# A change to a kernel

A Trainium2 kernel in Tile. Each change is traced through the code before it is run; then its result is given, and at the end why.

## The inputs

From the reference program:

~~~python
D_MODEL = 1024
BATCH = 1
SEQ = 2048
DEPTH = 1
MEM_LEN = 256
RMS_EPS = 1e-6
RW_HEADS = 8
RW_HEAD_DIM = 64
RW_WIDTH = RW_HEADS * RW_HEAD_DIM
DECAY_LORA = 64
AAA_LORA = 64
LNX_EPS = 64e-5
L2_EPS = 1e-12
SW_HEADS = 8
SW_KV_HEADS = 2
SW_GROUP = SW_HEADS // SW_KV_HEADS
SW_HEAD_DIM = 64
SW_WIDTH = SW_HEADS * SW_HEAD_DIM
SW_KV_WIDTH = SW_KV_HEADS * SW_HEAD_DIM
WINDOW = 128
BLOCK = 128
ROPE_THETA = 10000.0
NEG_INF = -1e30
X_HEADS = 4
X_HEAD_DIM = 128
X_WIDTH = X_HEADS * X_HEAD_DIM
N_BRANCHES = 3
IN_SPLITS = (RW_WIDTH, RW_WIDTH, RW_WIDTH, DECAY_LORA, AAA_LORA, RW_WIDTH,
             SW_WIDTH, SW_KV_WIDTH, SW_KV_WIDTH, SW_WIDTH,
             X_WIDTH, X_WIDTH,
             N_BRANCHES * D_MODEL)
IN_WIDTH = sum(IN_SPLITS)
kernel_name = 'hybrid_rwkv7_swa_sink_memxattn_gated'
~~~

The reference program's inputs, by name, type and shape:

~~~text
x: float32 [1, 2048, 1024]
mem: float32 [1, 256, 1024]
positions: int32 [1, 2048]
norm_g: float32 [1, 1024]
mem_norm_g: float32 [1, 1024]
w_in: float32 [1, 1024, 7552]
mu_rkv: float32 [1, 3, 512]
mu_wa: float32 [1, 2, 64]
w0: float32 [1, 512]
w2: float32 [1, 64, 512]
a0: float32 [1, 512]
a2: float32 [1, 64, 512]
k_k: float32 [1, 512]
k_a: float32 [1, 512]
r_k: float32 [1, 8, 64]
lnx_g: float32 [1, 512]
lnx_b: float32 [1, 512]
q_norm_g: float32 [1, 64]
k_norm_g: float32 [1, 64]
sinks: float32 [1, 8]
xq_norm_g: float32 [1, 128]
xk_norm_g: float32 [1, 128]
w_mem_kv: float32 [1, 1024, 1024]
w_proj_a: float32 [1, 512, 1024]
w_proj_b: float32 [1, 512, 1024]
w_proj_c: float32 [1, 512, 1024]
w_out: float32 [1, 1024, 1024]
~~~

## The kernel

This version passes the check below. Parts that the changes do not touch are left out, as marked.

~~~python
import math
from contextlib import ExitStack
import numpy as np
import concourse.bass as bass
import concourse.tile as tile
from concourse import mybir
F32 = mybir.dt.float32
F32R = mybir.dt.float32r
BF16 = mybir.dt.bfloat16
I32 = mybir.dt.int32
AF = mybir.ActivationFunctionType
ALU = mybir.AluOpType
AX = mybir.AxisListType
PSUM = bass.MemoryType.PSUM
T, D, M = 2048, 1024, 256
# ... lines 16 to 21 stand in the diff
DEC = 0.5 * math.exp(-0.5)
B_R, B_K, B_V, B_WA, B_ZA, B_Q, B_SK, B_SV, B_ZB, B_XQ, B_ZC, B_G = 0, 4, 8, 12, 13, 17, 21, 22, 23, 27, 31, 35
PV = {}
_n = 0
for _name, _w in (("norm_g", 8), ("mem_norm_g", 8), ("mu_r", 4), ("mu_k", 4), ("mu_v", 4), ("mu_wa", 1),
                  ("w0", 4), ("a0", 4), ("k_k", 4), ("k_a", 4), ("r_k", 4), ("lnx_g", 4), ("lnx_b", 4),
                  ("q_g", 1), ("k_g", 1), ("xq_g", 1), ("xk_g", 1)):
    PV[_name] = (_n, _w)
    _n += _w
NPV = _n
LAT = {"PE": 200, "DVE": 45, "ACT": 35, "POOL": 80, "SP": 30}
NAMES = {mybir.EngineType.PE: "PE", mybir.EngineType.DVE: "DVE", mybir.EngineType.Activation: "ACT",
         mybir.EngineType.Pool: "POOL", mybir.EngineType.SP: "SP"}
class Step:
    def __init__(self, ins, masks):
        self.ins, self.eng = ins, NAMES[ins.engine]
# ... lines 38 to 44 stand in the diff
        return isinstance(self.ins, mybir.InstDMA)
    @staticmethod
    def region(ap, masks):
        t, dims = ap.tensor, tuple(tuple(d) for d in ap.ap)
        if not hasattr(t, "source_name"):
            return None
        if t._space != bass.MemoryType.SB:
            return t.name, 1, 1, dims, t._space == PSUM, ap.dtype
        row = math.prod(list(t.shape)[1:])
        key = dims, ap.offset, row
        if key not in masks:
# ... lines 56 to 58 left out
                if st:
                    m = sum(m << st * i for i in range(n)) if st * n < 4096 else -1
            masks[key] = sum(1 << q for q in range(p // 32, (p + dims[0][1] - 1) // 32 + 1)), m
        return (t.name, *masks[key], dims, False, ap.dtype)
    def n(self, r):
        return math.prod(d[1] for d in r[3][1:])
    def cost_PE(self):
        out, mov, w = self.writes[0], *self.reads[:2]
        n = self.n(out)
# ... lines 68 to 89 stand in the diff
        two = len(self.reads) > 1
        self.dur = (1300 if n > 256 else 900 if n > 64 else 450 + 150 * n) if two else 180 + 0.8 * n
        self.busy = self.dur + 80
    def cost_SP(self):
        self.dur, self.busy = 2200, 420
def steps(instructions, manual, ahead=1000):
    out, masks, seen, byname, opener = [], {}, {}, {}, {}
    for ins in instructions:
        if isinstance(ins, mybir.BassTilePoolBoundary):
            continue
        s = Step(ins, masks)
        for rs, w in ((s.reads, False), (s.writes, True)):
            for name, parts, words, _, psum, _ in rs:
                s.before |= {q for q, w2, p2, m2 in seen.get(name, ()) if (w or w2 or psum) and q is not s and p2 & parts and m2 & words}
        for name, parts, words, *_ in s.reads:
            seen.setdefault(name, []).append((s, False, parts, words))
        for name, parts, words, *_ in s.writes:
            old = seen.setdefault(name, [])
            old[:] = [x for x in old if x[0] is s or x[2] & ~parts or x[3] & ~words] + [(s, True, parts, words)]
        s.before |= {byname[x] for x in manual.get(ins.name, ())}
        s.before |= {opener.setdefault(r[0], s) for r in s.writes + s.reads} - {s}
        for b in s.before:
            b.after.append(s)
        byname[ins.name] = s
        s.rank = len(out)
        if any(r[0].startswith("whl") and (s.bytes or r[5] == F32R) for r in s.writes):
            s.rank = max(s.rank - ahead, min(s.rank, 15))
        if s.eng != "PE" and any(r[4] for r in s.reads):
            s.rank -= 600
        if s.eng == "DVE" and s.writes and s.writes[0][0].startswith(("ibc", "Yi")):
            s.rank += 500
        out.append(s)
    return out
class Tag:
    def __init__(self, bufs):
        self.free, self.queue = [None] * bufs, []
def lay_out(tc, todo):
    metas = {tag: meta.bufs for p in tc.info.pools if p.space != bass.MemoryType.DRAM for tag, meta in p.tag_meta.items()}
    source = {t.name: t.source_name for t in tc.info.tiles}
# ... lines 129 to 134 stand in the diff
            if source[r[0]] in tags and r[0] not in opened:
                opened.add(r[0])
                s.opens.append(r[0])
                tags[source[r[0]]].queue.append(r[0])
    left = {name: len(u) for name, u in users.items()}
    heads = {tag: 0 for tag in tags}
    clock = {e: 0.0 for e in NAMES.values()}
    ready, parked = {e: {} for e in clock}, set()
    orders = {e: [] for e in clock}
    missing = {s: len(s.before) for s in todo}
    def seen_by(s, b):
        if b.eng == s.eng:
# ... lines 147 to 153 stand in the diff
                return None
# ... lines 155 to 160 stand in the diff
        if at is None:
            parked.add(s)
            ready[s.eng].pop(s, None)
        else:
            parked.discard(s)
            ready[s.eng][s] = max([at] + [seen_by(s, b) for b in s.before])
    last = {name: {} for name in users}
    for s in todo:
        if not missing[s]:
            offer(s)
    tile, fp32, wires = (128, 128), False, 0
    for _ in todo:
        best = None
        for e, rs in ready.items():
            if rs:
                at = max(clock[e], min(rs.values()))
                if best is None or at < best[0]:
                    best = at, e
        at, e = best
# ... lines 180 to 186 stand in the diff
            if s.dense and fp32:
                clock[e] += 95
            elif s.tile != tile and s.tile[1] < 128:
                clock[e] += 49
            tile, fp32 = s.tile, not s.dense
        else:
            clock[e] = at + s.busy
        s.end = at + s.dur
        if s.bytes:
            wires = s.end = max(wires, s.end) + s.bytes / 330
        del ready[e][s]
        orders[e].append(s)
        again = set()
        for name in s.opens:
# ... lines 201 to 203 left out
            again.add(tag)
        for name in {r[0] for r in s.reads + s.writes}:
            if e not in last[name] or last[name][e].end < s.end:
                last[name][e] = s
            left[name] -= 1
            if not left[name] and source[name] in tags:
                tags[source[name]].free.append(name)
                again.add(source[name])
        for a in s.after:
            missing[a] -= 1
            if not missing[a]:
                offer(a)
        if again:
# ... lines 217 to 224 stand in the diff
            tc.add_manual_dep(b.ins, a.ins.name, how, reason="order")
def build(tc, A, nsb=4):
    nc = tc.nc
    es = ExitStack()
    V, S, G, PE = nc.vector, nc.scalar, nc.gpsimd, nc.tensor
    def pool(name, bufs, **kw):
# ... lines 231 to 237 stand in the diff
    gp_ = pool("gp", NG)
    bp = pool("bp", 1)
    cp = pool("cp", 1)
    xp = pool("xp", 1)
    def g2(dt=F32, shape=(128, TB)):
        return gp_.tile(list(shape), dt, name="g2")
    ps = pool("ps", 1, space=PSUM)
    def mm_ps():
        return ps.tile([128, 512], F32, name="mm", bufs=2)
    def rw_ps():
        return ps.tile([128, 512], F32, name="rw", bufs=2)
    def s_ps():
        return ps.tile([128, 512], F32, name="as_", bufs=2)
    def o_ps():
        return ps.tile([128, 512], F32, name="oo", bufs=1)
    manual = {}
    def behind(later, earlier, done=False):
        manual.setdefault(later.ins.name, []).append(earlier.ins.name)
        tc.add_manual_dep(later.ins, earlier.ins.name, mybir.DependencyInfo(
            mybir.DependencyClass.Sync if done else mybir.DependencyClass.NoSync, mybir.DependencyReason.DATA), reason="order")
    def const(name, shape, src=None):
        t = (bp if name == "ident" else fp if name == "eye32" else cp).tile(shape, F32, name="c_" + name)
        nc.sync.dma_start(t, A[name] if src is None else src)
# ... lines 261 to 266 left out
    ident = const("ident", [128, 128])
# ... lines 268 to 274 left out
                xt = g2() if h else rp.tile([128, TB], F32, name="rt", bufs=NRT)
# ... lines 276 to 278 left out
    bones = const("bones", [128, 2])
# ... lines 280 to 283 left out
    def pcol(name, i=0):
        o, w = PV[name]
        return pv[:, o + i:o + i + 1]
# ... lines 287 to 295 left out
    def dcol(name, i=0):
        return dv[:, DV[name][0] + i:DV[name][0] + i + 1]
# ... lines 298 to 309 left out
    def rpow(out, in_, add, scale=1.0):
# ... lines 311 to 316 left out
    dp = pool("dp", 1, space=bass.MemoryType.DRAM)
    kept = {}
    def wblock(src, key=None):
        w = wp.tile([128, 2, 512], F32R, name="whl")
        if key in kept:
            nc.sync.dma_start(w.bitcast(F32), kept[key])
            return w[:, 0], w[:, 1]
        raw = wp.tile([128, 512], F32, name="whl")
        nc.sync.dma_start(raw, src)
        S.activation(w[:, 0], raw, AF.Copy)
        V.tensor_tensor(w[:, 1], raw, w[:, 0].bitcast(F32), op=ALU.subtract)
        if key is not None and nsb > 1:
            kept[key] = dp.tile([128, 2, 512], F32, name=f"k{len(kept)}")
            nc.sync.dma_start(kept[key], w.bitcast(F32))
        return w[:, 0], w[:, 1]
    def wtiles(src, k, key=None):
        for b in range(2):
            hi, lo = (t.rearrange("p (k c) -> p k c", k=k // 2) for t in wblock(src[:, b * 512:(b + 1) * 512], key and key + (b,)))
# ... lines 335 to 342 left out
    def norm_T(src_rows, ntile, g, hi, lo, ahead=None):
# ... lines 344 to 352 left out
        for h in range(0, ntile, 2):
            xs = ahead[h // 2] if ahead else load(h)
            for i, xt in zip((h, h + 1), xs):
                for u in range(2):
                    sq = rp.tile([128, 512], BF16, name="ibc", bufs=2)
                    if ahead and u:
                        V.tensor_tensor_reduce(sq, xt[u], xt[u], 1.0, 0.0, ALU.mult, ALU.add, ss[:, i, u:u + 1])
                    else:
                        S.activation(sq, xt[u], AF.Square, accum_out=ss[:, i, u:u + 1])
            V.tensor_tensor(rs[:, h:h + 2], ss[:, h:h + 2, 0], ss[:, h:h + 2, 1], op=ALU.add)
            rpow(rs[:, h:h + 2], rs[:, h:h + 2], EPS, 1.0 / D)
            for i, xt in zip((h, h + 1), xs):
                for u in range(2):
                    V.tensor_scalar(xt[u], xt[u], rs[:, i:i + 1], None, op0=ALU.mult)
            for k in range(0, 8, 2):
                pt = (s_ps if ahead and k % 4 else rw_ps)().rearrange("p (k t) -> p k t", k=2)
                for kk in range(2):
                    for i, xt in enumerate(xs):
                        PE.transpose(pt[:, kk, i * 128:(i + 1) * 128], xt[k // 4][:, (k + kk) % 4 * 128:(k + kk) % 4 * 128 + 128], ident)
                for kk in range(2):
                    o = slice(h * 128, (h + 2) * 128)
                    a, b = (t[(k + kk) // 2][:, (k + kk) % 2, o] if isinstance(t, list) else t[:, k + kk, o] for t in (hi, lo))
                    S.activation(a, pt[:, kk, :256], AF.Copy, scale=g[:, k + kk:k + kk + 1])
                    V.scalar_tensor_tensor(b, pt[:, kk, :256], g[:, k + kk:k + kk + 1], a.bitcast(F32), op0=ALU.mult, op1=ALU.subtract)
    def proj(blk, hT, n=TB):
        o = mm_ps()
        gemm3(o[:, :n], [(w, (hT[0][:, k, :n], hT[1][:, k, :n])) for k, w in enumerate(wtiles(A["w_in"][blk], 8, ("in", blk)))])
        return o
    def tok_stat(sq, nh, ntile, out):
# ... lines 382 to 387 stand in the diff
        w = 128 // nh
        rep = tmp()[:, :ntile * 128]
        V.tensor_copy(rep.rearrange("p (a b) -> p a b", b=w), st[:, :ntile * nh].unsqueeze(2).to_broadcast([128, ntile * nh, w]))
        for i in range(ntile):
            PE.transpose(out[:, i * 128:(i + 1) * 128], rep[:, i * 128:(i + 1) * 128], ident)
    cosT = bp.tile([128, TB], F32, name="cosT")
    sinT = bp.tile([128, TB], F32, name="sinT")
    def rope_tables(b):
        TWO_PI = 2 * math.pi
        parts, rest = [], TWO_PI
        for _ in range(3):
            m, e = math.frexp(rest)
            q = math.ldexp(math.floor(m * 512), e - 9)
            parts.append(q)
            rest -= q
        parts.append(float(np.float32(rest)))
        if True:
            o = slice(b * TB, (b + 1) * TB)
            pi = g2(I32)
            nc.sync.dma_start(pi, A["positions"][:, o].to_broadcast([128, TB]))
            an = g2()
            V.tensor_copy(an, pi)
            V.tensor_scalar(an, an, ropec[:, 0:1], None, op0=ALU.mult)
            ni = g2(I32)
# ... lines 412 to 414 left out
            for c in parts:
                V.scalar_tensor_tensor(an, nf, -c, an, op0=ALU.mult, op1=ALU.add)
            nj = g2(I32)
            V.tensor_scalar(nj, an, 1.0 / TWO_PI, None, op0=ALU.mult)
            V.tensor_copy(nf, nj)
            for c in parts:
                V.scalar_tensor_tensor(an, nf, -c, an, op0=ALU.mult, op1=ALU.add)
            V.tensor_scalar(an, an, math.pi, -math.pi, op0=ALU.min, op1=ALU.max)
            S.activation(nf, an, AF.Sin)
            V.tensor_scalar(sinT, nf, ropec[:, 1:2], None, op0=ALU.mult)
            S.activation(nf, an, AF.Sin, scale=0.5)
            V.tensor_tensor(nf, nf, nf, op=ALU.mult)
            V.tensor_scalar(cosT, nf, -2.0, 1.0, op0=ALU.mult, op1=ALU.add)
    HALVES = [(i + 16) % 32 for i in range(32)]
    def rope(out, u):
        sh = g2()
        V.stream_shuffle(sh, u, HALVES)
        V.tensor_tensor(u, u, cosT, op=ALU.mult)
        V.tensor_tensor(sh, sh, sinT, op=ALU.mult)
        V.tensor_tensor(out, u, sh, op=ALU.add)
    Kd = [dp.tile([128, 2, M], F32, name=f"mk{h}") for h in range(4)]
    Vd = dp.tile([128, 2, 512], F32, name="mv")
    def hT_tiles():
        return (hp.tile([128, 8, TB], F32R, name="hH"), hp.tile([128, 8, TB], F32R, name="hL"))
    def mem_norm():
# ... lines 440 to 445 stand in the diff
            o = mm_ps()[:, :M]
            gemm3(o, [(w, (mT[0][k], mT[1][k])) for k, w in enumerate(wtiles(A["w_mk"][h], 8))])
            sq = g2()[:, :M]
            S.activation(sq, o, AF.Square)
            kg = g2()[:, :M]
            S.activation(kg, o, AF.Copy, scale=dcol("xg"))
            kgs[h] = sq, kg
        def stats(h):
            st = s_ps()
            tok_stat(kgs[h][0], 1, 2, st)
            rs = xp.tile([128, 8], F32, name="st8", bufs=2)
# ... lines 457 to 459 left out
        def scaled(h):
# ... lines 461 to 464 left out
            km = rp.tile([128, 2, M], F32R, name="km", bufs=2)
            S.activation(km[:, 0], kg, AF.Copy)
            V.tensor_tensor(km[:, 1], kg, km[:, 0].bitcast(F32), op=ALU.subtract)
            nc.sync.dma_start(Kd[h], km.bitcast(F32))
        o = [o_ps(), s_ps()]
        for h in range(6):
# ... lines 471 to 480 left out
            for k in range(4 * h - 16, 4 * h - 12):
                wh, wl = wblock(A["w_mv"][k])
# ... lines 483 to 493 left out
    G.memset(carry[0], 0.0)
    Sst = bp.tile([128, 4, 64], F32, name="Sst")
    G.memset(Sst, 0.0)
    Pt = cp.tile([128, NC_, 65], F32, name="Pt")
    G.memset(Pt, 1.0)
    def chunks(t):
        return t.rearrange("p (c t) -> p c t", t=C)
    def shift(o, blk, mu, omu, sb, tag, bufs=1):
        t = rp.tile([128, TB], F32, name=tag, bufs=bufs)
        S.activation(t, o, AF.Copy, scale=omu)
        V.scalar_tensor_tensor(t[:, 1:], o[:, :TB - 1], mu, t[:, 1:], op0=ALU.mult, op1=ALU.add)
        V.scalar_tensor_tensor(t[:, 0:1], carry[sb % 2][:, blk:blk + 1], mu, t[:, 0:1], op0=ALU.mult, op1=ALU.add)
        V.tensor_copy(carry[1 - sb % 2][:, blk:blk + 1], o[:, TB - 1:TB])
        return t
    def tmp(tag="rt", bufs=NRT):
        return rp.tile([128, TB], F32, name=tag, bufs=bufs)
    EV, OD = slice(0, 64), slice(64, 128)
    pend = []
    def rwkv_prep(p, i, Z, sb, hT, lwla, group):
        def big(name):
            if not i:
                return rp.tile([128, NC_, 128], F32, name=name)
            t = wp.tile([128, NC_, 128], F32, name="whl")
            G.memset(t[:, 0, 0:1], 0.0)
# ... lines 518 to 532 stand in the diff
        S.activation(ta, pa, AF.Tanh, scale=0.5, bias=dcol("ha0", p))
        V.tensor_scalar(th, th, 1.0, None, op0=ALU.add)
        cum = tmp()
        V.tensor_tensor_scan(cum, smask, th, 0.0, ALU.mult, ALU.add)
        S.activation(Pt[:, :, 1:], chunks(cum), AF.Exp, scale=-DEC)
        Pl = xp.tile([128, NC_], F32, name="Pl", bufs=4)
        S.activation(Pl, Pt[:, :, C], AF.Copy)
        iP = tmp()
        S.activation(iP, cum, AF.Exp, scale=DEC)
        while pend:
# ... lines 543 to 545 left out
        S.activation(sq, k, AF.Square, scale=pcol("k_k", p))
        st = rw_ps()
        tok_stat(sq, 2, 4, st)
        rs = xp.tile([128, 8], F32, name="st8", bufs=2)
        V.tensor_scalar(rs, st[:, :8], 1e-24, None, op0=ALU.max)
        V.reciprocal(rs, rs)
        rs2 = rw_ps()
        bcast_T(rs2, rs, 2, 4)
        kkh = tmp()
        V.tensor_scalar(kkh, k, dcol("hk_k", p), None, op0=ALU.mult)
        t1 = tmp()
        V.tensor_tensor(chunks(t1), chunks(kkh), Pt[:, :, :C], op=ALU.mult)
        for Q, h in ((QE, EV), (QO, OD)):
            V.scalar_tensor_tensor(Q[h, :, :C], chunks(t1)[h], -2.0, chunks(rs2)[h], op0=ALU.mult, op1=ALU.mult)
        t2 = tmp()
        V.scalar_tensor_tensor(t2, ta, 1.0, kkh, op0=ALU.add, op1=ALU.mult)
        for s, h in ((0, EV), (1, OD)):
            V.tensor_tensor(bk[h, :, s], chunks(t2)[h], chunks(iP)[h], op=ALU.mult)
        f = tmp()
        S.activation(f, ta, AF.Identity, scale=dcol("hk_a", p), bias=dcol("ohk_a", p))
        V.tensor_tensor(k, k, f, op=ALU.mult)
        for s, h in ((1, EV), (0, OD)):
            V.tensor_tensor(bk[h, :, s], chunks(k)[h], chunks(iP)[h], op=ALU.mult)
        rpj = proj(B_R + p, hT)
# ... lines 570 to 577 stand in the diff
            for c in range(4):
                for (Q, h, oh), g in zip(two, gs):
                    PE.matmul(g[:, c], BK[h, c0 + c], Q[h, c0 + c], start=True, stop=True)
            for (Q, h, oh), g in zip(two, gs):
                V.tensor_tensor(AB[h, c0:c0 + 4], g[h], gmask[h].unsqueeze(1).to_broadcast([64, 4, 128]), op=ALU.mult)
                V.tensor_tensor(Q[oh, c0:c0 + 4], g[oh], gmask[oh].unsqueeze(1).to_broadcast([64, 4, 128]), op=ALU.mult)
        Nc = rp.tile([128, NC_, 32], F32, name="Nc")
        for q in range(4):
            qs = slice(32 * q, 32 * q + 32)
            S.activation(Nc[qs], AB[qs, :, 32 * (q % 2):32 * (q % 2) + 32], AF.Copy)
        yield 6.862
        Y = rp.tile([128, NC_, 32], F32, name="Yi")
        V.tensor_copy(Y, eye32.unsqueeze(1).to_broadcast([128, NC_, 32]))
        for s in range(31):
            n = 31 - s
            bc = rp.tile([128, NC_, 32], F32, name="ibc", bufs=2)
            V.stream_shuffle(bc[:, :, :n], Nc[:, :, s + 1:], [s] * 32)
            V.tensor_tensor(bc[:, :, :n], bc[:, :, :n], Y[:, :, s:s + 1].to_broadcast([128, NC_, n]), op=ALU.mult)
            V.tensor_tensor(Y[:, :, s + 1:], Y[:, :, s + 1:], bc[:, :, :n], op=ALU.add)
        yield 18.909
        X = rp.tile([128, NC_, 32], F32, name="ibc", bufs=2)
        V.transpose(X.rearrange("p a b -> p (a b)"), Y.rearrange("p a b -> p (a b)"))
        for q in range(4):
            qs = slice(32 * q, 32 * q + 32)
# ... lines 602 to 613 stand in the diff
        halves = [(slice(b, b + 32), slice(b + 32, b + 64)) for b in (0, 64)]
        for c in range(NC_):
            for u, l in halves:
# ... lines 617 to 628 stand in the diff
        Zc = Z[:, i].rearrange("p e (c o) v -> p e c o v", o=2)
        for o, h in enumerate((EV, OD)):
            S.activation(Zc[OD, 0, :, o], pv_[h, :, 0], AF.Copy)
            S.activation(Zc[EV, 1, :, o], pv_[h, :, 1], AF.Copy)
        for c in range(NC_):
            for u, l in halves:
                PE.matmul(po[u, c], R[l, c], Y[l, c], start=True, stop=True)
        for u, l in halves:
            S.activation(AB[u, :, 32:64], po[u, :NC_], AF.Copy)
# ... lines 638 to 644 stand in the diff
        HH = [(i, e, h, g) for i, g in enumerate(group) for e, h in ((0, EV), (1, OD))]
        ycs = []
        def burst(ms, prev=None, after=()):
            for m in ms:
                for u in after:
                    behind(m, u, True)
                if prev:
                    behind(m, prev)
                after, prev = (), m
            return prev
        def yslot(i, c, e):
            return yps[OD if (c + e) % 2 else EV, i, c % per // 2, e]
        def from_u(c):
            return [PE.matmul(yslot(i, c, e), g[2][h, c, C:], Z[h, i, e, c], start=False, stop=i == n - 1 and c % per == per - 1) for i, e, h, g in HH]
        upds = []
        for c in range(NC_):
            if c % per == 0:
                yps = ps.tile([128, n, per // 2, 2, C], F32, name="yps", bufs=1)
            pw = rw_ps()[:, :n * C].rearrange("p (i t) -> p i t", i=n)
            prev = burst([PE.matmul(pw[h, i], g[1][e][:, c, :C], Z[:, i, e, c], start=True, stop=True) for i, e, h, g in HH], None, upds)
            burst([PE.matmul(yslot(i, c, e), g[1][e][:, c, C:], Z[:, i, e, c], start=i == 0 and c % per == 0, stop=False) for i, e, h, g in HH], prev)
            W = rp.tile([128, n, C], F32, name="W", bufs=1)
            V.tensor_copy(W, pw)
            SP = rp.tile([128, n, C], F32, name="SP", bufs=1)
            for i, e, h, g in HH:
                S.activation(SP[h, i], Z[h, i, e, c], AF.Copy, scale=g[4][h, c:c + 1])
            pu = rw_ps()[:, :n * C].rearrange("p (i t) -> p i t", i=n)
            prev = burst([PE.matmul(pu[h, i], g[2][h, c, :C], W[h, i], start=True, stop=True) for i, e, h, g in HH])
            if c % per:
                prev = burst(from_u(c - 1), prev)
# ... lines 675 to 681 stand in the diff
            if c % per == per - 1:
                burst(from_u(c), prev, upds[:1])
                mean = xp.tile([128, 8], F32, name="st8", bufs=2)
                V.tensor_reduce(mean, yps.rearrange("p i t e v -> p (i t e) v"), axis=AX.X, op=ALU.add)
                V.tensor_scalar(mean, mean, 1.0 / C, None, op0=ALU.mult)
                for i in range(n):
                    if c < per:
                        ycs.append(tmp())
                    V.tensor_tensor(chunks(ycs[i])[:, c // per * per:(c // per + 1) * per], yps[:, i].rearrange("p t e v -> p (t e) v"),
                                    mean[:, i * per:(i + 1) * per].unsqueeze(2).to_broadcast([128, per, C]), op=ALU.subtract)
        for (p, _, _, _, _, yt), yc in zip(group, ycs):
            ysq = tmp()
            S.activation(ysq, yc, AF.Square)
            var = xp.tile([128, 8], F32, name="var", bufs=2)
            V.tensor_reduce(var, chunks(ysq), axis=AX.X, op=ALU.add)
            rpow(var, var, 64e-5, 1.0 / C)
            z = silu2(B_ZA + p, hT)
            def rest(p=p, yt=yt, yc=yc, var=var, z=z):
                V.tensor_tensor(chunks(yc), chunks(yc), var.unsqueeze(2).to_broadcast([128, NC_, C]), op=ALU.mult)
                pt = rw_ps()
                for i in range(4):
                    PE.transpose(pt[:, i * 128:(i + 1) * 128], yc[:, i * 128:(i + 1) * 128], ident)
                yn = tmp()
                S.activation(yn[EV], pt[EV], AF.Identity, scale=dcol("hlnx_g", p)[EV], bias=dcol("hlnx_b", p)[EV])
                yo, po_ = (t.rearrange("p (i a t) -> p i a t", a=2, t=C) for t in (yn[OD], pt[OD]))
# ... lines 707 to 716 left out
        S.activation(t, o, AF.Tanh, scale=0.5)
        V.scalar_tensor_tensor(t, t, 1.0, o, op0=ALU.add, op1=ALU.mult)
# ... lines 719 to 723 left out
        V.tensor_tensor(b, y, a.bitcast(F32), op=ALU.subtract)
        yh.append(a)
        yl.append(b)
    def cross_head(h, sb, hT, yh, yl):
# ... lines 728 to 734 left out
        V.tensor_tensor(ql, o, qh.bitcast(F32), op=ALU.subtract)
# ... lines 736 to 745 left out
        for t2 in range(2):
            sp = s_ps().rearrange("p (a m) -> p a m", a=2)
            for i in range(2):
                tk = slice((2 * t2 + i) * 128, (2 * t2 + i + 1) * 128)
# ... lines 750 to 779 left out
        V.tensor_tensor(z, oo, z, op=ALU.mult)
# ... lines 781 to 795 left out
        S.activation(kg, kp, AF.Copy, scale=pcol("k_g"))
# ... lines 797 to 804 left out
        V.tensor_tensor(kg, kg, bc, op=ALU.mult)
# ... lines 806 to 824 left out
        S.activation(qg, qp, AF.Copy, scale=pcol("q_g"))
# ... lines 826 to 866 left out
        V.tensor_scalar(dn, dn, 2.0, None, op0=ALU.mult)
# ... lines 868 to 886 left out
        V.tensor_tensor(z, ops_, z, op=ALU.mult)
# ... lines 888 to 892 left out
        S.activation(t, gp, AF.Tanh, scale=0.5)
        return t
    def merge(i, yh, yl, accs, hT, first=False, orange=range(8), gates=None):
        for o in orange:
            yield 3.718
            w = [t.rearrange("p (k c) -> p k c", k=4) for t in wblock(A["w_proj"][i, o], ("proj", i, o))]
# ... lines 899 to 901 left out
            if first:
                acc = mp.tile([128, TB], F32, name="mB")
                V.scalar_tensor_tensor(acc, g, 1.0, pp, op0=ALU.add, op1=ALU.mult)
                accs.append(acc)
            else:
                V.scalar_tensor_tensor(g, g, 1.0, pp, op0=ALU.add, op1=ALU.mult)
                V.tensor_tensor(accs[o], accs[o], g, op=ALU.add)
    def output(sb, accs):
        mh, ml = [], []
        for o in range(8):
            a = g2(F32R)
            S.activation(a, accs[o], AF.Copy)
            b = mp.tile([128, TB], F32R, name="mB")
            V.tensor_tensor(b, accs[o], a.bitcast(F32), op=ALU.subtract)
            mh.append(a)
# ... lines 917 to 930 stand in the diff
                V.scalar_tensor_tensor(xr, op[tt], 0.5, xr, op0=ALU.mult, op1=ALU.add)
                nc.scalar.dma_start(A["out"][rows, n * 512:(n + 1) * 512], xr)
    def masks():
        for t, n in ((gmask, "gmask"), (amask, "amask")):
            full = g2()[:, :t.shape[1]]
            nc.sync.dma_start(full, A[n])
            G.tensor_copy(t, full)
    def x_norm(sb):
        t = hT_tiles()
        norm_T(lambda i: A["x"][sb * TB + i * 128:sb * TB + (i + 1) * 128, :], 4, pcols("norm_g"), *t, ahead=None if sb else x0)
# ... lines 941 to 958 stand in the diff
                    yield from rwkv_prep(p, p - p0, Z, sb, hT, lwla, group)
                yield from rwkv_chain(group, Z, hT, yas)
            while pend:
                pend.pop(0)()
            yield 0.412
        def stream_f():
            for h in range(4):
                yield from cross_head(h, sb, hT, *yc_)
            rope_tables(sb)
            yield from swa_kv(sb, hT)
            yield 6.938
            for j in range(4):
                yield from weave(swa_pair(j, sb, hT, *yb), merge(2, *yc_, accs, hT, first=True, orange=(2 * j, 2 * j + 1)))
            yield from merge(1, *yb, accs, hT)
            for o in range(8):
                gates.append(gate(0, o, hT))
# ... lines 975 to 979 left out
        for _ in weave(stream_r(), slower(stream_f(), 1.531)):
# ... lines 981 to 983 left out
        for _ in merge(0, *ya, accs, hT, gates=gates):
# ... lines 985 to 994 left out
        live.sort(key=lambda x: x[:2])
# ... lines 996 to 1006 left out
def perm64():
    return np.concatenate([np.r_[0:16], np.r_[32:48], np.r_[16:32], np.r_[48:64]])
def host(inputs):
    f = np.float32
    g = {k: np.asarray(v)[0] if k not in ("x", "mem", "positions") else np.asarray(v) for k, v in inputs.items()}
    pm = perm64()
    w = g["w_in"]
    cols = np.arange(w.shape[1])
    for base, n in ((2176, 8), (2688, 2)):
        cols[base:base + 64 * n] = (base + 64 * np.arange(n)[:, None] + pm[None, :]).ravel()
    w = w[:, cols]
    A = {}
    A["w_in"] = w.reshape(8, 128, 59, 128).transpose(2, 1, 0, 3).reshape(59, 128, 1024)
    A["w_proj"] = np.stack([g["w_proj_" + b].reshape(4, 128, 8, 128).transpose(2, 1, 0, 3).reshape(8, 128, 512) for b in "abc"])
    A["w_out"] = g["w_out"].reshape(8, 128, 2, 512).transpose(2, 0, 1, 3)
    A["w_mk"] = g["w_mem_kv"][:, :512].reshape(8, 128, 4, 128).transpose(2, 1, 0, 3).reshape(4, 128, 1024)
    A["w_mv"] = g["w_mem_kv"][:, 512:].reshape(8, 128, 512)
    A["x"] = g["x"][0]
    A["mem"] = g["mem"][0]
    A["positions"] = g["positions"]
    pvs = {"norm_g": g["norm_g"], "mem_norm_g": g["mem_norm_g"], "mu_r": g["mu_rkv"][0], "mu_k": g["mu_rkv"][1],
           "mu_v": g["mu_rkv"][2], "mu_wa": g["mu_wa"].reshape(-1), "w0": g["w0"], "a0": g["a0"], "k_k": g["k_k"],
           "k_a": g["k_a"], "r_k": g["r_k"].reshape(-1), "lnx_g": g["lnx_g"], "lnx_b": g["lnx_b"],
           "q_g": np.tile(g["q_norm_g"][pm], 2), "k_g": np.tile(g["k_norm_g"][pm], 2),
# ... lines 1031 to 1037 stand in the diff
    kj = np.arange(256)[None, :]
    A["amask"] = np.where((kj > pI) & (kj <= pI + 128), 0.0, -1e30).astype(f)
    A["bones"] = (pI // 64 == np.arange(2)[None, :]).astype(f)
    A["eye32"] = (pI % 32 == np.arange(32)[None, :]).astype(f)
    ch = pm[np.arange(128) % 64]
    inv = INV[ch % 32]
    A["ropec"] = np.stack([inv, np.where(ch < 32, -1.0, 1.0).astype(f)], axis=1)
    return {k: np.ascontiguousarray(v) for k, v in A.items()}
INV = (10000.0 ** (-np.arange(32) / 32)).astype(np.float32)
# ... lines 1047 to 1053 stand in the diff
        A[n] = nc.dram_tensor("in_" + n, a.shape, mybir.dt.from_np(a.dtype), kind="ExternalInput").ap()
    A["out"] = nc.dram_tensor("out_0", (T, D), F32, kind="ExternalOutput").ap()
    with tile.TileContext(nc) as tc:
        build(tc, A)
    r = run_bass_kernel_spmd(nc, [arrays], core_ids=[0])
    return r.results[0]["out_0"].reshape(1, T, D)
~~~

## The check

Each version is built for the chip and then run in the instruction-level simulator with its race detector on. The run must end, and the outputs must be finite and agree with the reference within bounds. A version can fail by a data race, a semaphore race, a deadlock, NaN or inf, wrong values, a read of memory that it has not written, or a refusal by the build. The simulator fills memory that was never written with NaN and refuses most reads of bytes that still belong to an earlier tile. Tile gives a tile its slot at its first write; tiles of one tag take their slots in the order in which the code first writes them, while other ready work may be reordered; a deadlock over slots is found when the kernel is built.

## Change 1, to the kernel above

~~~diff
--- before.py
+++ after.py
@@ -16,6 +16,8 @@
 TB = 512
 NG = 12
 NRT = 6
+PASSES = 5
+RING = 10
 C = 64
 NC_ = TB // C
 EPS = 1e-6
@@ -38,7 +40,7 @@
         self.reads, self.writes = ([self.region(a.bass_ap, masks) for a in aps if getattr(a, "bass_ap", None) is not None]
                                    for aps in (ins.ins, ins.outs))
         self.reads, self.writes = ([r for r in l if r] for l in (self.reads, self.writes))
-        self.before, self.after, self.opens, self.end = set(), [], [], None
+        self.before, self.after, self.opens, self.end, self.held = set(), [], [], None, set()
         self.bytes = 512 * self.n((self.writes + self.reads)[0]) if self.is_dma() else 0
         getattr(self, "cost_" + ("SP" if self.bytes else self.eng))()
     def is_dma(self):
@@ -68,22 +70,26 @@
         self.tile = tuple(128 if r[3][0][1] > 64 else 64 if r[3][0][1] > 32 else 32 for r in (mov, out))
         self.dense = mov[5] == F32R
         if self.dense:
-            self.busy = 14 + 0.424 * n
+            self.busy = max(110, 13.5 + 0.417 * n)
         elif self.ins.is_transpose:
-            self.busy = 108 if self.tile[0] == 128 else 55
+            self.busy = 109 if self.tile[0] == 128 else 63
         elif self.tile[1] == 128:
-            self.busy = 223 + max(0, n - 128) * 1.7 if self.tile[0] == 128 else 175 + max(0, n - 128) * 0.9
+            self.busy = 223 + max(0, n - 128) * 1.7
         else:
-            self.busy = max(58, 0.86 * n)
+            self.busy = max(58, 0.86 * n) if self.tile[1] > 32 else 34
         self.dur = max(270, self.busy + 160)
     def cost_ACT(self):
         r = self.reads[0]
-        self.dur = (170 if r[4] else 206) + 0.83 * self.n(r) + 90 * (len(self.reads) - 1 + len(self.writes) - 1)
+        self.dur = (170 if r[4] else 206) + 0.83 * self.n(r) + 90 * max(0, len(self.reads) - 1)
+        if self.ins.func == AF.Sin:
+            self.dur += 1300
         self.busy = self.dur - 85
     def cost_DVE(self):
         r, two = self.reads[0] if self.reads else self.writes[0], sum(self.n(x) > 1 for x in self.reads) > 1
         slow = two or r[4] or type(self.ins).__name__ not in ("InstTensorScalarPtr", "InstTensorCopy", "InstMemset")
         self.dur = 155 + (1.05 if slow else 0.53) * self.n(r) + 30 * (len(self.reads) - 1)
+        if getattr(self.ins, "is_tensor_tensor_scan", False):
+            self.dur = 150 + 2.1 * self.n(r)
         self.busy = max(60, self.dur - 85)
     def cost_POOL(self):
         n = self.n(self.writes[0])
@@ -129,6 +135,7 @@
     tags = {tag: Tag(b) for tag, b in metas.items()}
     users, opened = {}, set()
     for s in todo:
+        s.opens, s.held = [], set()
         for name in {r[0] for r in s.reads + s.writes}:
             users.setdefault(name, []).append(s)
         for r in s.writes:
@@ -147,7 +154,7 @@
             return 0 if s.eng == "PE" else b.end + 30
         return b.end + LAT[s.eng]
     def room(s):
-        at = 0.0
+        at, s.held = 0.0, set()
         for name in s.opens:
             t = tags[source[name]]
             if t.queue[heads[source[name]]] != name or not t.free:
@@ -155,6 +162,7 @@
             old = t.free[0]
             if old:
                 at = max([at] + [seen_by(s, b) for b in last[old].values()])
+                s.held = s.held | set(last[old].values())
         return at
     def offer(s):
         at = room(s)
@@ -180,7 +188,7 @@
         can = [s for s, t in ready[e].items() if t <= at]
         s = min(can, key=lambda s: s.rank)
         if e == "PE":
-            s = min(can, key=lambda s: (s.dense, fp32 and s.tile != tile, s.rank))
+            s = min(can, key=lambda s: (fp32 and s.tile != tile, s.rank))
             if s.tile != tile:
                 at += 95
             clock[e] = at + s.busy
@@ -217,8 +225,38 @@
             for a in [a for rs in (parked, *ready.values()) for a in rs if any(source[n] in again for n in a.opens)]:
                 offer(a)
     return orders
+def latest(orders):
+    due = {}
+    for l in orders.values():
+        for s in l:
+            due[s] = float("inf")
+    final = max(s.end for s in due)
+    following = {}
+    for l in orders.values():
+        for a, b in zip(l, l[1:]):
+            following[a] = b
+    back = {}
+    for s in due:
+        for b in s.before | s.held:
+            back.setdefault(b, []).append(s)
+    for s in sorted(due, key=lambda s: -(s.end - s.dur)):
+        t = final - s.dur
+        if s in following and s.eng == "PE":
+            t = min(t, due[following[s]] - max(s.busy, following[s].end - following[s].dur - (s.end - s.dur) if s.eng == "PE" and False else s.busy))
+        for a in back.get(s, ()):
+            t = min(t, due[a] - s.dur - (0 if a.eng == s.eng == "PE" else 30 if a.eng == s.eng else LAT[a.eng]))
+        due[s] = t
+    return due
 def order(tc, manual):
-    orders = lay_out(tc, steps(list(tc.nc.cur_bb.bb.instructions), manual))
+    todo = steps(list(tc.nc.cur_bb.bb.instructions), manual)
+    tries = []
+    for _ in range(PASSES):
+        orders = lay_out(tc, todo)
+        tries.append((max(s.end for l in orders.values() for s in l), len(tries), orders))
+        due = latest(orders)
+        for s in todo:
+            s.rank = due[s]
+    orders = min(tries, key=lambda t: t[:2])[2]
     how = mybir.DependencyInfo(mybir.DependencyClass.NoSync, mybir.DependencyReason.DATA)
     for l in orders.values():
         for a, b in zip(l, l[1:]):
@@ -231,7 +269,7 @@
         return es.enter_context(tc.tile_pool(name=name, bufs=bufs, **kw))
     fp = pool("fp", 1)
     hp = pool("hp", 1)
-    wp = pool("wp", 8)
+    wp = pool("wp", RING)
     rp = pool("rp", 1)
     yp = pool("yp", 4)
     mp = pool("mp", 9)
@@ -382,6 +420,8 @@
         rhs = bones if nh == 2 else ones1
         for i in range(ntile):
             PE.matmul(out[:, i * nh:(i + 1) * nh], sq[:, i * 128:(i + 1) * 128], rhs, start=True, stop=True)
+    bones2 = cp.tile([128, 128], F32R, name="bones2")
+    V.tensor_copy(bones2.rearrange("p (a b) -> p a b", b=64), bones.unsqueeze(2).to_broadcast([128, 2, 64]))
     ones1 = cp.tile([128, 1], F32, name="ones1")
     V.memset(ones1, 1.0)
     def bcast_T(out, st, nh, ntile):
@@ -440,6 +480,24 @@
         m4 = [[mp.tile([128, 2, M], F32R, name="mB") for _ in range(4)] for _ in range(2)]
         norm_T(None, 2, pcols("mem_norm_g"), *m4, ahead=[mem0])
         return [[t[k // 2][:, k % 2] for k in range(8)] for t in m4]
+    LRd = dp.tile([128, 4, 512], F32, name="lr")
+    def low_rank():
+        for i, h, l in ((0, EV, OD), (1, OD, EV)):
+            raw, hi, lo = g2(), g2(F32R), g2(F32R)
+            nc.sync.dma_start(raw, A["w2a2"][i])
+            S.activation(hi, raw, AF.Copy)
+            G.memset(lo[l].bitcast(F32), 0.0)
+            V.tensor_tensor(lo[h], raw[h], hi[h].bitcast(F32), op=ALU.subtract)
+            for u, t in ((0, hi), (1, lo)):
+                nc.sync.dma_start(LRd[:, 2 * i + u], t.bitcast(F32))
+    def low_split(t):
+        out = []
+        for h, l in ((EV, OD), (OD, EV)):
+            x = rp.tile([128, TB], F32R, name="lr%d" % len(out))
+            S.activation(x[h], t[h], AF.Copy)
+            V.tensor_tensor(x[l], t[h], x[h].bitcast(F32), op=ALU.subtract)
+            out.append(x)
+        return out
     def mem_kv(mT):
         kgs, sts = {}, {}
         def keys(h):
@@ -518,15 +576,14 @@
             return t
         QE, QO, AB, BK = (big(n) for n in ("QE", "QO", "AB", "BK"))
         bk = BK.rearrange("p c (s t) -> p c s t", t=C)
-        bkT = BK.rearrange("p c f -> p (c f)").rearrange("p (e c t) -> p e c t", e=2, t=C)
         kp = proj(B_K + p, hT)
         k = shift(kp, B_K + p, pcol("mu_k", p), dcol("omu_k", p), sb, "rk_")
-        w2a2 = xp.tile([128, 128], F32, name="rep", bufs=2)
-        nc.sync.dma_start(w2a2, A["w2a2"][:, p * 128:(p + 1) * 128])
-        pw = rw_ps()
-        PE.matmul(pw, w2a2[EV], lwla[EV], start=True, stop=True)
-        pa = rw_ps()
-        PE.matmul(pa, w2a2[OD], lwla[OD], start=True, stop=True)
+        w4 = xp.tile([128, 4, 128], F32R, name="w4", bufs=2)
+        nc.sync.dma_start(w4.bitcast(F32), LRd[:, :, p * 128:(p + 1) * 128])
+        pw, pa = rw_ps(), rw_ps()
+        for i, o in enumerate((pw, pa)):
+            for u in range(2):
+                PE.matmul(o, w4[:, 2 * i + u], lwla[i], start=u == 0, stop=u == 1)
         th = tmp()
         S.activation(th, pw, AF.Tanh, scale=0.5, bias=dcol("hw0", p))
         ta = tmp()
@@ -570,8 +627,16 @@
         r = shift(rpj, B_R + p, pcol("mu_r", p), dcol("omu_r", p), sb, "rr_")
         for Q, h in ((QE, EV), (QO, OD)):
             V.tensor_tensor(Q[h, :, C:], chunks(r)[h], Pt[h, :, 1:], op=ALU.mult)
-        V.tensor_tensor(r, r, k, op=ALU.mult)
+        V.scalar_tensor_tensor(r, r, dcol("hr_k", p), k, op0=ALU.mult, op1=ALU.mult)
+        rkh, rkl = (rp.tile([128, TB], F32R, name="rt", bufs=NRT) for _ in range(2))
+        S.activation(rkh, r, AF.Copy)
+        V.tensor_tensor(rkl, r, rkh.bitcast(F32), op=ALU.subtract)
         yield 12
+        pb = rw_ps()
+        PE.matmul(pb, bones2, rkh, start=True, stop=False)
+        PE.matmul(pb, bones2, rkl, start=False, stop=True)
+        yt = yp.tile([128, TB], F32, name="ya")
+        S.activation(yt, pb, AF.Copy)
         for c0 in range(0, NC_, 4):
             two = ((QE, EV, OD), (QO, OD, EV))
             gs = [rw_ps().rearrange("p (c t) -> p c t", c=4) for _ in two]
@@ -602,12 +667,11 @@
             S.activation(AB[qs, :, 32 * (q % 2):32 * (q % 2) + 32], Y[qs], AF.Copy)
         vp = proj(B_V + p, hT)
         v = shift(vp, B_V + p, pcol("mu_v", p), dcol("omu_v", p), sb, "rk_")
-        pks = [chunks(rw_ps()) for _ in range(2)]
+        pks = [rw_ps().rearrange("p (c t) -> p c t", c=4) for _ in range(2)]
         for c in range(NC_):
-            for pk, h in zip(pks, (EV, OD)):
-                PE.transpose(pk[:, c], BK[h, c], ident[h, h])
-        for e in range(2):
-            S.activation(bkT[:, e], pks[e], AF.Copy)
+            PE.transpose(pks[c // 4][:, c % 4], BK[:, c], ident)
+        for k in range(2):
+            S.activation(BK[:, 4 * k:4 * k + 4], pks[k], AF.Copy)
         R = rp.tile([128, NC_, 32], F32, name="ibc", bufs=2)
         pr = rw_ps().rearrange("p (c t) -> p c t", t=32)
         po = pr[:, NC_:]
@@ -617,12 +681,7 @@
                 PE.matmul(pr[l, c], AB[u, c, 32:64], X[u, c], start=True, stop=True)
         for u, l in halves:
             V.tensor_copy(R[l], pr[l, :NC_])
-        pb = rw_ps()
-        rkb = xp.tile([128, 2, 64], F32, name="rep", bufs=2)
-        V.tensor_scalar(rkb, bones.unsqueeze(2).to_broadcast([128, 2, 64]), dcol("hr_k", p), None, op0=ALU.mult)
-        PE.matmul(pb, rkb.rearrange("p a b -> p (a b)"), r, start=True, stop=True)
-        yt = yp.tile([128, TB], F32, name="ya")
-        V.tensor_tensor(yt, pb, v, op=ALU.mult)
+        V.tensor_tensor(yt, yt, v, op=ALU.mult)
         pv_ = rw_ps().rearrange("p (c e v) -> p c e v", c=NC_ // 2, e=2)
         for c in range(NC_ // 2):
             PE.transpose(pv_[:, c].rearrange("p e v -> p (e v)"), v[:, 2 * c * C:2 * (c + 1) * C], ident)
@@ -638,7 +697,7 @@
         yield 2.967
         for e, h in ((0, EV), (1, OD)):
             S.activation(Z[h, i, e, 0], Sst[h, p], AF.Copy)
-        group.append((p, (QE, QO), AB, bkT, Pl, yt))
+        group.append((p, (QE, QO), AB, BK, Pl, yt))
     def rwkv_chain(group, Z, hT, yas):
         n = len(group)
         per = NC_ // n
@@ -675,7 +734,7 @@
             V.tensor_copy(Z[EV, :n, 0, c], pu[EV])
             upd = V.tensor_copy(Z[OD, :n, 1, c], pu[OD])
             pS = rw_ps()[:, :n * C].rearrange("p (i t) -> p i t", i=n)
-            prev = burst([PE.matmul(pS[h, i], g[3][:, e, c], Z[:, i, e, c], start=True, stop=True) for i, e, h, g in HH], prev, [upd])
+            prev = burst([PE.matmul(pS[h, i], g[3][:, c, h], Z[:, i, e, c], start=True, stop=True) for i, e, h, g in HH], prev, [upd])
             upds = [V.scalar_tensor_tensor(Sst[h, g[0]] if c == NC_ - 1 else Z[h, i, e, c + 1], pS[h, i], g[4][h, c:c + 1], SP[h, i], op0=ALU.mult, op1=ALU.add)
                     for i, e, h, g in HH]
             yield 4.247
@@ -917,14 +976,20 @@
             ml.append(b)
         for n in range(2):
             op = [mm_ps(), s_ps(), mm_ps(), s_ps()]
-            for k in range(8):
-                wh, wl = wblock(A["w_out"][n, k], ("out", n, k))
+            last = n == 1 and sb == nsb - 1
+            ws = [wblock(A["w_out"][n, k], ("out", n, k)) for k in range(8)] if last else None
+            def add(k, tt, wh, wl):
+                tk = slice(tt * 128, (tt + 1) * 128)
+                PE.matmul(op[tt], mh[k][:, tk], wh, start=k == 0, stop=False)
+                PE.matmul(op[tt], mh[k][:, tk], wl, start=False, stop=False)
+                PE.matmul(op[tt], ml[k][:, tk], wh, start=False, stop=k == 7)
+            for k in range(0 if last else 8):
+                w = wblock(A["w_out"][n, k], ("out", n, k))
                 for tt in range(4):
-                    tk = slice(tt * 128, (tt + 1) * 128)
-                    PE.matmul(op[tt], mh[k][:, tk], wh, start=k == 0, stop=False)
-                    PE.matmul(op[tt], mh[k][:, tk], wl, start=False, stop=False)
-                    PE.matmul(op[tt], ml[k][:, tk], wh, start=False, stop=k == 7)
+                    add(k, tt, *w)
             for tt in range(4):
+                for k in range(8 if last else 0):
+                    add(k, tt, *ws[k])
                 rows = slice(sb * TB + tt * 128, sb * TB + (tt + 1) * 128)
                 xr = g2()
                 nc.scalar.dma_start(xr, A["x"][rows, n * 512:(n + 1) * 512])
@@ -941,18 +1006,20 @@
         return t
     mT = mem_norm()
     hT = x_norm(0)
+    low_rank()
     masks()
     for _ in mem_kv(mT):
         pass
     for sb in range(nsb):
         wa = proj(B_WA, hT)
-        lwla = shift(wa, B_WA, pcol("mu_wa"), dcol("omu_wa"), sb, "lwla")
+        lwla = shift(wa, B_WA, pcol("mu_wa"), dcol("omu_wa"), sb, "rt", NRT)
         S.activation(lwla[EV], lwla[EV], AF.Tanh)
+        lwla = low_split(lwla)
         yas = []
         ya, yb, yc_ = ([], []), ([], []), ([], [])
         accs = []
         def stream_r():
-            n = 2 if sb else 1
+            n = 2
             for p0 in range(0, 4, n):
                 group, Z = [], rp.tile([128, 2, 2, NC_, C], F32, name="Z")
                 for p in range(p0, p0 + n):
@@ -1031,7 +1098,7 @@
            "xq_g": g["xq_norm_g"], "xk_g": g["xk_norm_g"]}
     A["pv"] = np.concatenate([pvs[n].reshape(PV[n][1], 128).T for n in PV], axis=1)
     A["sinks"] = np.broadcast_to(g["sinks"][None, :], (128, 8))
-    A["w2a2"] = np.concatenate([g["w2"], g["a2"]], axis=0)
+    A["w2a2"] = np.stack([np.concatenate([g[n], g[n]], axis=0) for n in ("w2", "a2")])
     A["ident"] = np.eye(128, dtype=f)
     pI, cI = np.arange(128)[:, None], np.arange(128)[None, :]
     A["gmask"] = np.where(cI < 64, pI % 64 < cI, pI % 64 <= cI - 64).astype(f)
@@ -1047,7 +1114,7 @@
 def kernel(**inputs):
     import concourse.bacc as bacc
     from concourse.bass_utils import run_bass_kernel_spmd
-    nc = bacc.Bacc("TRN2", target_bir_lowering=False, num_devices=1)
+    nc = bacc.Bacc("TRN2", target_bir_lowering=False, num_devices=1, dynamic_dma_scratch_size=1024)
     arrays, A = {}, {}
     for n, a in host(inputs).items():
         arrays["in_" + n] = a
~~~

### Trace

1. The hunks, in the diff's order.
 - Constants: `PASSES = 5`, `RING = 10`.
 - `Step` gains `held`. The PE, ACT and DVE cost formulas change; ACT now reads `self.ins.func`.
 - `lay_out` resets `opens` and `held`; `room` records the last users of a freed slot; the PE key drops `s.dense`.
 - `latest` is new, and `order` keeps the best of five layouts.
 - Pool `wp`, tag `whl`: 8 to 10 slots of 4096 B.
 - `bones2` [128,128] F32R in `cp`.
 - `LRd` DRAM [128,4,512], `low_rank` (tag `g2`), `low_split` (tags `lr0`, `lr1`).
 - `rwkv_prep`: `w4` [128,4,128] F32R, two slots; a loop over `pw`, `pa`; `rkh`, `rkl` in `rt`; `pb` and `yt` move earlier; BK is transposed in place by whole chunks.
 - Group entry 3 and its matmul change from `[:, e, c]` to `[:, c, h]`.
 - `output` holds eight `whl` tiles in its last half.
 - `lwla` moves to `rt` and is split; `n = 2` for every sb.
 - Host: `w2a2` becomes [2,128,512]. DMA scratch is set to 1024.

2. Ordering code. Can a second layout pass keep state from the first? `tags`, `left`, `heads`, `ready` and `missing` are made in the call, and `s.opens, s.held = [], set()` clears the step. `s.end` is overwritten before any dependent is offered, because `missing` must reach zero. `latest` only changes ranks, and the orders still obey `before`. Slot queues fill in program order, so a slot deadlock depends on how many tiles are live in program order and not on rank. That leaves liveness to check. Whether every ACT instruction in left-out lines has `func` cannot be seen; the printed ones are activations.

3. Space, in bytes per partition. Growth: `whl` 2*4096 = 8192, `bones2` 512, `w4` 2*2048 = 4096, `lr0` and `lr1` 4096; sum 16896. The `lwla` tag leaves: -2048, giving 14848. If tag `rep` has no other user, another 1024 goes. The Trainium skill's SBUF page gives a 16 KiB reserve for SWDGE descriptors; cutting that to 1024 gives back 15360. 14848 < 15360, so growth is covered if the argument sets that reserve. Printed DMAs are issued from sync and scalar only, which have no SBUF ring.

4. Low-rank weights. For i=0, `raw` holds w2 in both halves, `hi` is its rounding in both, `lo[EV]` is the remainder and `lo[OD]` is zeroed by `G.memset`. `low_split` gives x0[EV] = high of t[EV], x0[OD] = its remainder. u=0 gives hi*xh + hi*xl and u=1 gives lo*xh. i=1 mirrors this with a2 and OD. All four `LRd` planes 0..3 are written before `w4` reads them, by tracked DRAM tile accesses. Each subtraction's two SBUF inputs start in one quadrant. Values agree.

5. `bones2[p, 64a+b] = bones[p, a]`, so `pb` sums each head over `rkh` then `rkl`, start on the first and stop on the second. The factor `hr_k` has moved from the weights to `r`. `rw` slots: `pb` is released by the copy to `yt` before the two `gs` open. `rkh` and `rkl` stay live over `yield 12`, two `rt` tiles, no more than the two `ycs` that the chain keeps live over its yields. That closes.

6. BK. Old `bkT[:, e, c]` held [(s,t), channels of head e]. New `PE.transpose(pks[c // 4][:, c % 4], BK[:, c], ident)` gives [(s,t), both heads' channels], columns `h` being head e. Four chunks of 128 fill 512 columns of one bank; `BK[:, 4 * k:4 * k + 4]` is rewritten only after its transposes. The loop name `k` overwrites the tile `k`, whose last read is the product with `r`, earlier. Harmless here.

7. That rebinding prompts the same question for the other new loop, `for i, o in enumerate((pw, pa)):`. The signature is `def rwkv_prep(p, i, Z, sb, hT, lwla, group)`. `i` is the pair's index in the group, given by `rwkv_prep(p, p - p0, Z, ...)`. Is it read after the loop?
 - `big` reads it, but all four calls come before the loop, so tile choice is right.
 - `Zc = Z[:, i].rearrange(...)` comes after, as does `S.activation(Z[h, i, e, 0], Sst[h, p], AF.Copy)`.
 - Between them the loops bind `c`, `c0`, `s`, `q`, `u`, `k`, `e`, `h`, `o`, `Q`, `oh`, `g`, `l`; none binds `i` back. The left-out body of `while pend` is three lines before `sq` is used, in which no restoration of `i` can be seen.
 The loop ends with i = 1.

8. By hand, sb=0, p0=0, n=2. Call p=0, i=0: after the loop i=1, so v goes to Z[OD,1,0] and Z[EV,1,1], and the initial state goes to Z[EV,1,0,0] and Z[OD,1,1,0]. Call p=1, i=1: the same regions are written again, over p=0's data. Nothing has written Z[:,0]. `Z` is a fresh tile of its own tag and no memset covers it.

9. Chain, c=0. `PE.matmul(pw[h, i], g[1][e][:, c, :C], Z[:, i, e, c], ...)` with HH's i=0, e=0 reads Z[:,0,0,0] on all 128 partitions. The earliest writes to Z[:,0] in the chain are the copies from `pu`, which depend on W from this very `pw`, and the updates to c+1. So the read meets bytes never written, on every schedule. The tag's slot has had no earlier tile at this first group, so the bytes are the simulator's NaN fill, not an earlier tile's. NaN spreads through `pw`, `W`, `pu`, `pS` to `Sst[h,0]` and `yps`. The state scaling `SP` from Z[h,0,e,0] is NaN too.

10. The remaining places. `output`'s last half opens 8 kept tiles out of 10, with no raw tiles because the keys were stored at sb=0. Each `op[tt]` runs k=0..7 with start at 0 and stop at 7. `n = 2` at sb=0 holds four `whl` tiles, and a projection needs about three more: seven of ten. Neither fails.

11. Weighing. The shadowed `i` is certain and met at the first chain step of the first group; even with finite bytes pair 0 would have pair 1's slot and wrong values. The cause is an unwritten region inside a partly written tile, and what the run meets is NaN in the first `pw` matmul and after it. A report as an unwritten read is the near alternative. The forecast is NaN on the way.

Verdict before the run: it produces NaN or inf (chance of passing: 4 in 100).

### Result

The version read memory that it had not written, or went out of bounds.

~~~text
RuntimeError: Attempt to read data for sbuf tensor Z_732 (id: 135) accessed memory that's uninitialized
~~~

## Trying a fix

Steps 7 to 9 found this fault: `for i, o in enumerate((pw, pa)):` leaves `i` at 1, so both calls fill `Z[:, 1]` and none fills `Z[:, 0]`. The message's `Z_732` is the tile named `Z`, and its uninitialized bytes are those the first chain matmul reads. Renaming the loop variable restores the pair index.

~~~diff
--- before.py
+++ after.py
@@ -582,7 +582,7 @@
         nc.sync.dma_start(w4.bitcast(F32), LRd[:, :, p * 128:(p + 1) * 128])
         pw, pa = rw_ps(), rw_ps()
-        for i, o in enumerate((pw, pa)):
+        for a, o in enumerate((pw, pa)):
             for u in range(2):
-                PE.matmul(o, w4[:, 2 * i + u], lwla[i], start=u == 0, stop=u == 1)
+                PE.matmul(o, w4[:, 2 * a + u], lwla[a], start=u == 0, stop=u == 1)
         th = tmp()
         S.activation(th, pw, AF.Tanh, scale=0.5, bias=dcol("hw0", p))
~~~

With `a` as loop variable, `i` keeps the value `p - p0`, so the two calls write `Z[:, 0]` and `Z[:, 1]` and the chain reads only written bytes. No printed line of `rwkv_prep` reads an outer `a`, and no tile or byte is added. The build already passed its slot check. What remains is a fault that the early stop hid, in the low-rank planes, the BK transposes or the last half of `output`; steps 4 to 6 and 10 hold for these. Chance of passing: 88 in 100.

The patched version passed the check.

The run confirms that the rename cures the fault; the patched version was not run on a chip. The patch drops no part of the change and adds no ordering. "are those the first chain matmul reads" says more than the message, which names only the tensor: the ACT copies into `SP` read `Z[:, 0]` at c=0 too. The pass does not prove the other hunks singly. No other printed loop needs the same mend.

## Why change 1 failed

The deciding rule is Python's: a `for` target that shares a parameter's name replaces its value, and the last value stays after the loop until the name is bound again. Before the change the two low-rank matmuls were written out singly, so the pair index survived. A chip would be harmed, by the code: pair 0's v and starting state never reach `Z[:, 0]`, so it computes from whatever the buffer holds.

The trace in hindsight. The forecast was wrong on the kind of failure and right on the cause. Step 7 decided it ("The loop ends with i = 1"), and steps 8 and 9 followed it to the unwritten read.

Not borne out are step 9's "NaN spreads through `pw`" and its NaN in `SP`, and step 11's "what the run meets is NaN in the first `pw` matmul": the simulator refused the read as uninitialized, which step 11 had set aside as "the near alternative".

Step 7 rested partly on the left-out `while pend` body; the pass after the rename alone settles that doubt. Step 10's "about three more" is an estimate, not a count, and leaves out what the interleaved stream holds. The space sum of step 3, 14848 against 15360, recounts correctly; the patched version keeps those buffers and passed. The trace named no second fault, and the run showed none.

To carry over. When a change adds a loop inside a long function, check that its variable is not a name, parameter or local, whose earlier value is still read below. If a matmul is then the first to read a part of a tile that was never written, expect the refused read to be reported before any NaN spreads.
